# One hybrid transformer block: SSM, three attention branches, gated merge, FFN

A Trainium2 kernel in Tile, and a series of changes to it. Each change is traced through the code, then its result is given.

The kernel runs one block over 256 tokens, with the weights packed into `A["w"]` in the order that `stream()` gives. `fetch` brings a piece into a `raw` buffer, and `piece` splits it into `hi` and `lo` float32r parts on the scalar and vector engines; `three` combines them into matmul terms that accumulate in PSUM. Activations, branch outputs, gates and FFN results share 21 SBUF slots of tag `s`, while short-lived tiles rotate through the tags of the pool `wk`. Relative-bias rows and cumulative sums pass through the DRAM tiles `erow` and `cumrow`, from which `rows2` reads them back onto 128 partitions. Tile accesses order the engines, and a manual NoSync dependency in `group` keeps accumulation groups of one PSUM bank in turn.

## The inputs

The reference program's inputs, by name, type and shape:

~~~text
x: float32 [1, 256, 1024]
w_in: float32 [1, 1024, 9488]
conv_w: float32 [1, 4, 1024]
conv_b: float32 [1, 1024]
dt_bias: float32 [1, 8]
a_log: float32 [1, 8]
d_skip: float32 [1, 8]
ssm_norm_w: float32 [1, 512]
forget_bias: float32 [1, 8]
sinks: float32 [1, 8]
rel_bias: float32 [32, 16]
w_branch: float32 [1, 4, 512, 1024]
w_out: float32 [1, 1024, 1024]
norm_mix: float32 [1, 1024]
norm_ffn: float32 [1, 1024]
w_ffn_gate: float32 [1, 1024, 2816]
w_ffn_up: float32 [1, 1024, 2816]
w_ffn_down: float32 [1, 2816, 1024]
norm_final: float32 [1024]
~~~

## The kernel

This version passes the check below.

~~~python
import numpy as np
from contextlib import ExitStack
import concourse.bass as bass
import concourse.tile as tile
from concourse import mybir
from concourse._compat import with_exitstack
F32 = mybir.dt.float32
F32R = mybir.dt.float32r
AF = mybir.ActivationFunctionType
ALU = mybir.AluOpType
PSUM = bass.MemoryType.PSUM
NEG = -1.0e30
BIG = 3.0e38
EPS = 1e-6
Z0, XS0, BM0, CM0, DT0 = 0, 512, 1024, 1280, 1536
BQ0, BK0, BV0 = 1544, 2056, 2568
CQ0, CK0, CV0, CF0 = 3080, 3592, 4104, 4616
DQ0, DK0, DV0, G0 = 4624, 5136, 5264, 5392
WMAX = 2048
def rng(a, n):
    return list(range(a, a + n))
def in_proj_pieces():
    dq = [c for j in range(4) for h in (j, 4 + j) for c in rng(DQ0 + 64 * h, 64)]
    out = [("n0", rng(DT0, 8) + rng(CF0, 8) + rng(DV0, 128))]
    out += [("xbc%d" % j, rng(XS0 + 512 + 256 * j, 256)) for j in range(2)]
    out += [("xbc%d" % (2 + j), rng(XS0 + 256 * j, 256)) for j in range(2)]
    out += [("z%d" % j, rng(Z0 + 256 * j, 256)) for j in range(2)]
    out += [("qkB%d" % j, rng(BQ0 + 128 * j, 128) + rng(BK0 + 128 * j, 128)) for j in range(4)]
    out += [("vB%d" % j, rng(BV0 + 256 * j, 256)) for j in range(2)]
    out += [("qkC%d" % j, rng(CQ0 + 128 * j, 128) + rng(CK0 + 128 * j, 128)) for j in range(4)]
    out += [("vC%d" % j, rng(CV0 + 256 * j, 256)) for j in range(2)]
    out += [("kD", rng(DK0, 128))]
    out += [("qD%d" % j, dq[256 * j : 256 * j + 256]) for j in range(2)]
    out += [("g%d" % j, rng(G0 + 256 * j, 256)) for j in range(16)]
    return out
def stream():
    names = [n for n, _ in in_proj_pieces()]
    g = lambda b: ["g%d" % (4 * b + i) for i in range(4)]
    w = lambda b: ["wb%d%d" % (b, i) for i in range(2)]
    names = names[: names.index("g0")] + g(0) + g(1) + w(0) + g(2) + w(1) + g(3) + w(2) + w(3)
    names += ["wo%d%d" % (k, n) for k in range(2) for n in range(2)]
    return names + ["gu%d" % i for i in range(22)] + ["dn%d" % i for i in range(11)]
@with_exitstack
def hybrid_block_kernel(ctx: ExitStack, tc: tile.TileContext, A, out):
    nc = tc.nc
    pe, act, dve, pool = nc.tensor, nc.scalar, nc.vector, nc.gpsimd
    wp = ctx.enter_context(tc.tile_pool(name="wp", bufs=1))
    sp = ctx.enter_context(tc.tile_pool(name="sp", bufs=1))
    cp = ctx.enter_context(tc.tile_pool(name="cp", bufs=1))
    wk = ctx.enter_context(tc.tile_pool(name="wk", bufs=1))
    dr = ctx.enter_context(tc.tile_pool(name="dr", bufs=1, space=bass.MemoryType.DRAM))
    ps = ctx.enter_context(tc.tile_pool(name="ps", bufs=1, space=PSUM))
    def slot(name, shape=(128, 4, 256), dt=F32):
        return sp.tile(list(shape), dt, tag="s", name=name, bufs=21)
    def const(name, shape, dt=F32):
        return cp.tile(shape, dt, tag=name, name=name, bufs=1)
    WORK = {"w2": 6, "w1": 4, "sp": 2, "pp": 2, "pt": 3, "ff": 2, "rows": 3, "nm": 4, "sm": 4, "rs": 4, "esk": 4}
    def work(name, shape, tag, dt=F32):
        return wk.tile(shape, dt, tag=tag, name=name, bufs=WORK[tag])
    def acc(name, shape=(128, 512)):
        return ps.tile(list(shape), F32, tag="acc", name=name, bufs=4)
    def att(name, shape=(128, 512)):
        return ps.tile(list(shape), F32, tag="att", name=name, bufs=4)
    def flat(t):
        return t.rearrange("p a b -> p (a b)")
    def group(o, terms, after=None):
        n = len(terms)
        i = None
        for j, (l, r) in enumerate(terms):
            i = pe.matmul(o, l, r, start=j == 0, stop=j == n - 1)
            if j == 0 and after is not None:
                tc.add_manual_dep(i.ins, after.ins.name,
                                  mybir.DependencyInfo(mybir.DependencyClass.NoSync, mybir.DependencyReason.DATA),
                                  reason="accumulation groups of one bank in turn")
        return i
    def three(w, x, ks, wt):
        (wh, wl), (xh, xl) = w, x
        t = []
        for k in ks:
            t += [(wh(k), xh(k)), (wh(k), xl(k))]
        t += [(wl(k), xh(k)) for k in ks]
        return t if wt else [(b, a) for a, b in t]
    names = stream()
    sizes = {n: 8 * len(c) for n, c in in_proj_pieces()}
    woff = {}
    o_ = 0
    for n in names:
        woff[n] = o_
        o_ += 128 * sizes.get(n, WMAX)
    def fetch(name, cuts=1):
        n = sizes.get(name, WMAX)
        raw = wp.tile([128, WMAX], F32, tag="raw", name="raw_" + name, bufs=3)
        step = n // cuts
        for c in range(cuts):
            src = bass.AP(tensor=A["w"].tensor, offset=woff[name] + c * step, ap=[[n, 128], [1, step]])
            nc.sync.dma_start(raw[:, c * step : c * step + step], src)
        return raw
    def piece(name, cuts=1):
        n = sizes.get(name, WMAX)
        raw = fetch(name, cuts)
        hi = wp.tile([128, WMAX], F32R, tag="hi", name="hi_" + name, bufs=3)
        lo = wp.tile([128, WMAX], F32R, tag="lo", name="lo_" + name, bufs=3)
        step = n // max(cuts, 2)
        for a in range(0, n, step):
            b = a + step
            act.activation(hi[:, a:b], raw[:, a:b], AF.Copy)
            dve.tensor_tensor(lo[:, a:b], raw[:, a:b], hi[:, a:b].bitcast(F32), ALU.subtract)
        return hi, lo
    def cut(t, kk, n):
        return t[:, : kk * n].rearrange("p (k n) -> p k n", k=kk)
    nm_mix = const("nm_mix", [128, 8])
    act.dma_start(nm_mix, A["norm_mix"])
    xT = [slot("xT%d" % i) for i in range(2)]
    for c in range(4):
        nc.sync.dma_start(xT[c // 2][:, 2 * (c % 2) : 2 * (c % 2) + 2, :], A["xT"][:, 2 * c : 2 * c + 2, :])
    xn = [slot("xn%d" % t, (128, 1024)) for t in range(2)]
    for t in range(2):
        act.dma_start(xn[t], A["x"][128 * t : 128 * t + 128, :])
    def load(name, shape):
        t = const(name, shape)
        pool.dma_start(t, A[name])
        return t
    def row_bcast(name, n):
        t = const(name, [128, n])
        pool.dma_start(t, bass.AP(tensor=A[name].tensor, offset=0, ap=[[0, 128], [1, n]]))
        return t
    ident = load("ident", [128, 128])
    dtfb = row_bcast("dtfb", 16)
    alog = row_bcast("a_log", 8)
    taps = load("taps", [128, 8, 5])
    cumu = load("cumu", [128, 256])
    smask = load("smask", [128, 256])
    dsk = load("dsk", [128, 4])
    snw = load("ssm_norm_w", [128, 4])
    tab = const("tab", [33, 16])
    pool.memset(tab[32:33, :], 1.0)
    pool.dma_start(tab[0:32, :], A["rel_bias"])
    oneh = slot("oneh", (33, 2, 384))
    pool.dma_start(oneh, A["oneh"])
    amask = load("amask", [128, 384])
    sink = row_bcast("sinks", 8)
    nm_ffn = load("norm_ffn", [128, 8])
    ones = const("ones", [128, 128])
    pool.memset(ones, 1.0)
    mhalf = const("mhalf", [128, 2])
    pool.memset(mhalf, -0.5)
    xh = [slot("xh%d" % i, dt=F32R) for i in range(2)]
    xl = [slot("xl%d" % i, dt=F32R) for i in range(2)]
    for k in range(8):
        i, j = k // 4, k % 4
        v = xT[i][:, j, :]
        dve.tensor_scalar(v, v, nm_mix[:, k : k + 1], None, ALU.mult)
        act.activation(xh[i][:, j, :], v, AF.Copy)
        dve.tensor_tensor(xl[i][:, j, :], v, xh[i][:, j, :].bitcast(F32), ALU.subtract)
    def rms(name, ss, width):
        n = ss.shape[-1]
        ms = const(name + "_ms", [128, n])
        dve.tensor_scalar(ms, ss, 1.0 / width, EPS, ALU.mult, ALU.add)
        r = const(name, [128, n])
        pool.tensor_tensor(r, ms, mhalf[:, :n], ALU.pow)
        return r
    def rms_row(name, r):
        dg = work(name + "_dg", [128, 2, 128], "w1")
        p = att(name + "_row", [128, 2, 128])
        for t in range(2):
            dve.tensor_scalar(dg[:, t, :], ident, r[:, t : t + 1], None, ALU.mult)
        last = None
        for t in range(2):
            last = group(p[:, t, :], [(ones, dg[:, t, :])], last)
        return flat(p)
    ss1 = const("ss1", [128, 2])
    for t in range(2):
        act.activation(xn[t], xn[t], AF.Square, accum_out=ss1[:, t : t + 1])
    r1 = rms("r1", ss1, 1024)
    r1n = const("r1n", [128, 2])
    dve.tensor_scalar(r1n, r1, -1.0, None, ALU.mult)
    r1h = const("r1h", [128, 2])
    dve.tensor_scalar(r1h, r1, 0.5, None, ALU.mult)
    prow = rms_row("r1", r1)
    rb = const("rb", [128, 3, 256])
    for i, f in enumerate((0.125, 1.0, 0.5)):
        act.activation(rb[:, i, :], prow, AF.Copy, scale=f)
    erow = dr.tile([16, 384], F32, name="erow")
    def bias_rows():
        for i in range(2):
            p = att("e%d" % i, [128, 384])
            pe.matmul(p[0:8, :], tab[:, 8 * i : 8 * i + 8], oneh[:, i, :], start=True, stop=True)
            es = work("es%d" % i, [8, 384], "w2")
            act.activation(es, p[0:8, :], AF.Copy)
            pool.dma_start(erow[8 * i : 8 * i + 8, :], es)
    def tok(t):
        return slice(128 * t, 128 * t + 128)
    def nat_piece(name, hi, lo):
        p = acc(name, [128, 2, 256])
        hb, lb = cut(hi, 8, 256), cut(lo, 8, 256)
        last = None
        for t in range(2):
            last = group(p[:, t, :], three((lambda k: hb[:, k, :], lambda k: lb[:, k, :]),
                                           (lambda k: xh[k // 4][:, k % 4, tok(t)],
                                            lambda k: xl[k // 4][:, k % 4, tok(t)]), range(8), False), last)
        return p
    def tr_piece(name, hi, lo, n=256, x=None, banks=None):
        h, l = x or (xh, xl)
        p = acc(name, [128, n // 128, 256]) if banks is None else None
        hb, lb = cut(hi, 8, n), cut(lo, 8, n)
        last = None
        for j in range(n // 128):
            js = tok(j)
            o = p[:, j, :] if banks is None else banks[j]
            last = group(o, three((lambda k: hb[:, k, js], lambda k: lb[:, k, js]),
                                  (lambda k: h[k // 4][:, k % 4, :], lambda k: l[k // 4][:, k % 4, :]),
                                  range(8), True), last if banks is None else None)
        return p
    def rb2(i):
        return rb[:, i : i + 1, :].broadcast_to([128, 2, 256])
    vD = const("vD", [128, 2, 128])
    dtf = const("dtf", [128, 2, 16])
    cumrow = dr.tile([16, 256], F32, name="cumrow")
    cumn = const("cumn", [128, 2, 16])
    dt = const("dt", [128, 2, 16])
    def first_piece():
        w = cut(fetch("n0", 4), 8, 144)
        p = acc("n0", [128, 2, 144])
        last = None
        for t in range(2):
            last = group(p[:, t, :], [(xT[k // 4][:, k % 4, tok(t)], w[:, k, :]) for k in range(8)], last)
        for t in range(2):
            dve.scalar_tensor_tensor(dtf[:, t, 0:8], p[:, t, 0:8], r1[:, t : t + 1], dtfb[:, 0:8], ALU.mult, ALU.add)
            dve.scalar_tensor_tensor(dtf[:, t, 8:16], p[:, t, 8:16], r1n[:, t : t + 1], dtfb[:, 8:16],
                                     ALU.mult, ALU.subtract)
            act.activation(vD[:, t, :], p[:, t, 16:144], AF.Copy, scale=r1[:, t : t + 1])
        softplus_cums()
    def softplus_cums():
        u = dtf
        ab = const("sp_abs", [128, 2, 16])
        act.activation(ab, u, AF.Abs)
        e = const("sp_e", [128, 2, 16])
        act.activation(e, ab, AF.Exp, scale=-1.0)
        d = const("sp_d", [128, 2, 16])
        dve.tensor_scalar(d, e, 2.0, None, ALU.add)
        dve.reciprocal(d, d)
        s = const("sp_s", [128, 2, 16])
        dve.tensor_tensor(s, e, d, ALU.mult)
        t = const("sp_t", [128, 2, 16])
        dve.tensor_tensor(t, s, s, ALU.mult)
        p = const("sp_p", [128, 2, 16])
        dve.tensor_scalar(p, t, 1.0 / 19.0, None, ALU.mult)
        fl = lambda a: a.rearrange("p a b -> p (a b)")
        for c in range(8, 0, -1):
            dve.scalar_tensor_tensor(fl(p), fl(p), 1.0 / (2 * c + 1), fl(t), ALU.add, ALU.mult)
        dve.tensor_scalar(s, s, 2.0, None, ALU.mult)
        dve.scalar_tensor_tensor(fl(p), fl(p), 1.0, fl(s), ALU.add, ALU.mult)
        dve.scalar_tensor_tensor(fl(dt), fl(u), 0.0, fl(p), ALU.max, ALU.add)
        ea = const("ea", [128, 8])
        act.activation(ea, alog, AF.Exp)
        av = const("av", [128, 2, 16])
        for h in range(2):
            dve.scalar_tensor_tensor(av[:, h, 0:8], dt[:, h, 0:8], -1.0, ea, ALU.mult, ALU.mult)
        dve.tensor_copy(av[:, :, 8:16], dt[:, :, 8:16])
        p1 = att("cum_n", [128, 2, 16])
        last = group(p1[:, 0, :], [(cumu[:, 0:128], av[:, 0, :])])
        group(p1[:, 1, :], [(cumu[:, 128:256], av[:, 0, :]), (cumu[:, 0:128], av[:, 1, :])], last)
        dve.tensor_copy(cumn, p1)
        p2 = att("cum_t", [128, 256])
        pe.matmul(p2[0:16, :], av[:, 0, :], cumu, start=True, stop=False)
        pe.matmul(p2[0:16, 128:256], av[:, 1, :], cumu[:, 0:128], start=False, stop=True)
        ct = const("cum_ts", [16, 256])
        act.activation(ct, p2[0:16, :], AF.Copy)
        pool.dma_start(cumrow, ct)
    def rows2(name, src, width, r0, step, off, pstep):
        t = work(name, [128, 2, 256], "rows")
        pool.dma_start(t, bass.AP(tensor=src.tensor, offset=src.offset + r0 * width + off,
                                  ap=[[pstep, 128], [step * width, 2], [1, 256]]))
        return t
    tapsh = const("tapsh", [128, 8, 5])
    dve.tensor_scalar(tapsh, taps, 0.5, None, ALU.mult)
    bc = [slot("bc%d" % i, (128, 2, 256)) for i in range(2)]
    xs = slot("xs")
    zs = slot("zs")
    xc = slot("xc", (128, 2, 512))
    cbs = slot("cbs", (128, 2, 384))
    sqa = slot("sqa")
    yh, yl = {}, {}
    def new_y(br):
        yh[br], yl[br] = slot("yh" + br, dt=F32R), slot("yl" + br, dt=F32R)
    new_y("A")
    def half_silu(o, h, name):
        th = work(name, [128, 2, 256], "w2")
        act.activation(th, h, AF.Tanh)
        dve.scalar_tensor_tensor(flat(o), flat(th), 1.0, flat(h), ALU.add, ALU.mult)
    def conv(i, p):
        u = work("cu%d" % i, [128, 2, 259], "w2")
        dve.memset(u[:, :, 0:3], 0.0)
        dve.tensor_tensor(u[:, :, 3:259], p, rb2(1), ALU.mult)
        c = work("cc%d" % i, [128, 2, 256], "w2")
        for j in range(2):
            g = (2 * i + j + 4) % 8
            dve.tensor_scalar(c[:, j, :], u[:, j, 0:256], tapsh[:, g, 0:1], tapsh[:, g, 4:5], ALU.mult, ALU.add)
            for k in range(1, 4):
                dve.scalar_tensor_tensor(c[:, j, :], u[:, j, k : k + 256], tapsh[:, g, k : k + 1], c[:, j, :],
                                         ALU.mult, ALU.add)
        half_silu(bc[i] if i < 2 else xs[:, 2 * i - 4 : 2 * i - 2, :], c, "ct%d" % i)
    def silu_z(i, p):
        zh = work("zh%d" % i, [128, 2, 256], "w2")
        dve.tensor_tensor(zh, p, rb2(2), ALU.mult)
        half_silu(zs[:, 2 * i : 2 * i + 2, :], zh, "zt%d" % i)
    def cb_products():
        for g in range(2):
            p = att("cb%d" % g, [128, 384])
            pe.matmul(p[:, 0:256], bc[0][:, g, 0:128], bc[1][:, g, :], start=True, stop=True)
            pe.matmul(p[:, 256:384], bc[0][:, g, 128:256], bc[1][:, g, 128:256], start=True, stop=True)
            act.activation(cbs[:, g, :], p, AF.Copy)
    def xc_tiles(i):
        for c in (2 * i, 2 * i + 1):
            p = att("xct%d" % c, [128, 2, 128])
            for t in range(2):
                pe.transpose(p[:, t, :], xs[:, c, tok(t)], ident)
            for t in range(2):
                dve.tensor_tensor(xc[:, t, tok(c)].rearrange("p (h d) -> p h d", h=2),
                                  p[:, t, :].rearrange("p (h d) -> p h d", h=2),
                                  dt[:, t, 2 * c : 2 * c + 2].unsqueeze(2).broadcast_to([128, 2, 64]), ALU.mult)
    def pv(y, vs, ps_):
        for i in range(2):
            pe.matmul(y[64 * i : 64 * i + 64, :], vs[i][0], ps_[i][:, 0:256], start=True, stop=False)
        for i in range(2):
            pe.matmul(y[64 * i : 64 * i + 64, 128:256], vs[i][1], ps_[i][:, 256:384], start=False, stop=True)
    def vpair(v, c0, c1):
        return [[v[:, t, 64 * c : 64 * c + 64] for t in range(2)] for c in (c0, c1)]
    def ssd_pair(j):
        ac = rows2("ac%d" % j, cumrow, 256, 2 * j, 1, 0, 0)
        ws = []
        for i in range(2):
            h = 2 * j + i
            d = work("dec%d" % h, [128, 384], "sp")
            dve.scalar_tensor_tensor(d[:, 0:256], ac[:, i, :], cumn[:, 0, h : h + 1], smask, ALU.subtract, ALU.min)
            dve.scalar_tensor_tensor(d[:, 256:384], ac[:, i, 128:256], cumn[:, 1, h : h + 1], smask[:, 0:128],
                                     ALU.subtract, ALU.min)
            e = work("dex%d" % h, [128, 384], "pp")
            act.activation(e, d, AF.Exp)
            w = work("dw%d" % h, [128, 384], "pt")
            dve.tensor_tensor(w, e, cbs[:, j // 2, :], ALU.mult)
            ws.append(w)
        y = att("ya%d" % j, [128, 256])
        pv(y, vpair(xc, 2 * j, 2 * j + 1), ws)
        t = work("yd%d" % j, [128, 256], "w1")
        dve.scalar_tensor_tensor(t, xs[:, j, :], dsk[:, j : j + 1], y, ALU.mult, ALU.add)
        dve.tensor_tensor(t, t, zs[:, j, :], ALU.mult)
        act.activation(sqa[:, j, :], t, AF.Square)
        s = snw[:, j : j + 1]
        act.activation(yh["A"][:, j, :], t, AF.Copy, scale=s)
        dve.scalar_tensor_tensor(yl["A"][:, j, :], t, s, yh["A"][:, j, :].bitcast(F32), ALU.mult, ALU.subtract)
    def ssd_norm():
        p = att("ssa", [128, 2])
        last = None
        for t in range(2):
            last = group(p[:, t : t + 1], [(sqa[:, j, tok(t)], ones[:, 0:1]) for j in range(4)], last)
        return rms("ra", p, 512)
    def att_pair(br, j, heads, q, k, vs, addend, sinks=None):
        sts = []
        for i in range(2):
            hs = slice(64 * i, 64 * i + 64)
            nm_ = "%s%d" % (br, heads[i])
            s = att("s" + nm_, [128, 384])
            pe.matmul(s[:, 0:128], q[hs, 0:128], k[hs, 0:128], start=True, stop=True)
            pe.matmul(s[:, 128:384], q[hs, 128:256], k[hs, 0:256], start=True, stop=True)
            a0, a1 = addend(i)
            neg = work("sp" + nm_, [128, 384], "sp")
            nm = work("nm" + nm_, [128, 2], "nm")
            init = BIG if sinks is None else sinks[:, heads[i] : heads[i] + 1]
            dve.tensor_tensor_reduce(out=neg[:, 0:128], in0=s[:, 0:128], in1=a0, scale=-1.0, scalar=init,
                                     op0=ALU.add, op1=ALU.min, accum_out=nm[:, 0:1])
            dve.tensor_tensor_reduce(out=neg[:, 128:384], in0=s[:, 128:384], in1=a1, scale=-1.0, scalar=init,
                                     op0=ALU.add, op1=ALU.min, accum_out=nm[:, 1:2])
            p = work("p" + nm_, [128, 384], "pp")
            sm = work("sm" + nm_, [128, 2], "sm")
            act.activation(p[:, 0:128], neg[:, 0:128], AF.Exp, bias=nm[:, 0:1], scale=-1.0, accum_out=sm[:, 0:1])
            act.activation(p[:, 128:384], neg[:, 128:384], AF.Exp, bias=nm[:, 1:2], scale=-1.0, accum_out=sm[:, 1:2])
            if sinks is not None:
                es = work("es" + nm_, [128, 2], "esk")
                act.activation(es, nm, AF.Exp, bias=sink[:, heads[i] : heads[i] + 1])
                dve.tensor_tensor(sm, sm, es, ALU.add)
            r = work("r" + nm_, [128, 2], "rs")
            dve.reciprocal(r, sm)
            dve.tensor_scalar(p[:, 0:128], p[:, 0:128], r[:, 0:1], None, ALU.mult)
            dve.tensor_scalar(p[:, 128:384], p[:, 128:384], r[:, 1:2], None, ALU.mult)
            pt = att("pt" + nm_, [128, 384])
            for c in range(3):
                pe.transpose(pt[:, tok(c)], p[:, tok(c)], ident)
            pts = work("pts" + nm_, [128, 384], "pt")
            act.activation(pts, pt, AF.Copy)
            sts.append(pts)
        y = att("y%s%d" % (br, j), [128, 256])
        pv(y, vs, sts)
        act.activation(yh[br][:, j, :], y, AF.Copy)
        dve.tensor_tensor(yl[br][:, j, :], y, yh[br][:, j, :].bitcast(F32), ALU.subtract)
    def qk_pair(br, j):
        t = qk[br, j // 2]
        return t[:, 2 * (j % 2), :], t[:, 2 * (j % 2) + 1, :]
    def moba():
        new_y("B")
        for j in range(4):
            bt = rows2("bB%d" % j, erow, 384, 2 * j, 1, 0, 1)
            att_pair("B", j, (2 * j, 2 * j + 1), *qk_pair("B", j), vpair(v["B"], 2 * j, 2 * j + 1),
                     lambda i: (bt[:, i, 127::-1], bt[:, i, ::-1]))
    def fox():
        new_y("C")
        for j in range(4):
            cr = rows2("cr%d" % j, cumrow, 256, 8 + 2 * j, 1, 0, 0)
            def addend(i):
                h = 8 + 2 * j + i
                f = work("f%d" % h, [128, 384], "ff")
                dve.scalar_tensor_tensor(f[:, 0:128], cr[:, i, 0:128], cumn[:, 0, h : h + 1], amask[:, 0:128],
                                         ALU.subtract, ALU.add)
                dve.scalar_tensor_tensor(f[:, 128:384], cr[:, i, :], cumn[:, 1, h : h + 1], amask[:, 128:384],
                                         ALU.subtract, ALU.add)
                return f[:, 0:128], f[:, 128:384]
            att_pair("C", j, (2 * j, 2 * j + 1), *qk_pair("C", j), vpair(v["C"], 2 * j, 2 * j + 1), addend)
    nsink = const("nsink", [128, 8])
    dve.tensor_scalar(nsink, sink, -1.0, None, ALU.mult)
    def swa():
        new_y("D")
        for j in range(4):
            bt = rows2("bD%d" % j, erow, 384, 8 + j, 4, 0, 1)
            att_pair("D", j, (j, 4 + j), qD[:, j, :], kD[:, 0, :], vpair(vD, 0, 1),
                     lambda i: (bt[:, i, 127::-1], bt[:, i, ::-1]), nsink)
    qk, v, gates, mg = {}, {}, {}, {}
    kD = const("kD", [128, 1, 256])
    mth, mtl = [None, None], [None, None]
    def branch_out(b, nh):
        br = "ABCD"[b]
        hi, lo = piece("wb%d%d" % (b, nh))
        hb, lb = cut(hi, 4, 512), cut(lo, 4, 512)
        ns = slice(512 * nh, 512 * nh + 512)
        for t in range(2):
            p = acc("pb%d%d%d" % (b, nh, t))
            group(p, three((lambda k: hb[:, k, :], lambda k: lb[:, k, :]),
                           (lambda k: yh[br][:, k, tok(t)], lambda k: yl[br][:, k, tok(t)]), range(4), False))
            if b == 0:
                if nh == 0:
                    mg[t] = slot("mg%d" % t, (128, 1024))
                dve.scalar_tensor_tensor(mg[t][:, ns], gates[b, t][:, ns], 1.0, p, ALU.add, ALU.mult)
                continue
            m = mg[t][:, ns]
            tmp = work("gp%d%d%d" % (b, nh, t), [128, 512], "w2")
            dve.scalar_tensor_tensor(tmp, gates[b, t][:, ns], 1.0, p, ALU.add, ALU.mult)
            if b == 1:
                dve.scalar_tensor_tensor(m, m, ra[:, t : t + 1], tmp, ALU.mult, ALU.add)
            else:
                dve.tensor_tensor(m, m, tmp, ALU.add)
        if b < 3:
            return
        mth[nh], mtl[nh] = slot("mth%d" % nh, dt=F32R), slot("mtl%d" % nh, dt=F32R)
        for kp in range(2):
            k0 = 2 * kp
            tp = att("mt%d%d" % (nh, kp), [128, 2, 256])
            for i in range(2):
                for t in range(2):
                    pe.transpose(tp[:, i, tok(t)], mg[t][:, 512 * nh + 128 * (k0 + i) :][:, 0:128], ident)
            h_ = flat(mth[nh][:, k0 : k0 + 2, :])
            act.activation(h_, flat(tp), AF.Copy, scale=0.5)
            dve.scalar_tensor_tensor(flat(mtl[nh][:, k0 : k0 + 2, :]), flat(tp), 0.5, h_.bitcast(F32),
                                     ALU.mult, ALU.subtract)
    for name in names[: names.index("wo00")]:
        if name == "n0":
            first_piece()
            continue
        if name[:2] == "wb":
            branch_out(int(name[2]), int(name[3]))
            continue
        hi, lo = piece(name, 2 if name == "xbc0" else 1)
        i = int(name[-1]) if name != "kD" else 0
        if name[0] in "vg":
            p = nat_piece(name, hi, lo)
            for t in range(2):
                if name[0] == "v":
                    if i == 0 and t == 0:
                        v[name[1]] = slot(name, (128, 2, 512))
                    act.activation(v[name[1]][:, t, 256 * i : 256 * i + 256], p[:, t, :], AF.Copy,
                                   scale=r1[:, t : t + 1])
                else:
                    b, c = int(name[1:]) // 4, int(name[1:]) % 4
                    if c == 0:
                        gates[b, t] = slot("gate%d%d" % (b, t), (128, 1024))
                    act.activation(gates[b, t][:, 256 * c : 256 * c + 256], p[:, t, :], AF.Tanh,
                                   scale=r1h[:, t : t + 1])
        elif name[:3] == "xbc":
            conv(i, tr_piece(name, hi, lo))
            if i == 1:
                cb_products()
            elif i >= 2:
                xc_tiles(i - 2)
        elif name[0] == "z":
            silu_z(i, tr_piece(name, hi, lo))
            ssd_pair(2 * i)
            ssd_pair(2 * i + 1)
            if i == 1:
                ra = ssd_norm()
                bias_rows()
        elif name[:2] == "qk":
            br = name[2]
            if i % 2 == 0:
                qk[br, i // 2] = slot(name)
            dve.tensor_tensor(qk[br, i // 2][:, 2 * (i % 2) : 2 * (i % 2) + 2, :], tr_piece(name, hi, lo),
                              rb[:, 0:2, :], ALU.mult)
        elif name == "kD":
            dve.tensor_tensor(kD, tr_piece(name, hi, lo, 128), rb[:, 1:2, :], ALU.mult)
        else:
            if i == 0:
                qD = slot("qD")
            dve.tensor_tensor(qD[:, 2 * i : 2 * i + 2, :], tr_piece(name, hi, lo), rb2(0), ALU.mult)
        if name == "vB1":
            moba()
        elif name == "vC1":
            fox()
        elif name == "qD1":
            swa()
    xT2 = [slot("xTr%d" % i) for i in range(2)]
    for i in range(2):
        pool.dma_start(xT2[i], A["xT"][:, 4 * i : 4 * i + 4, :])
    x2T = [slot("x2T%d" % i) for i in range(2)]
    x2h = [slot("x2h%d" % i, dt=F32R) for i in range(2)]
    x2l = [slot("x2l%d" % i, dt=F32R) for i in range(2)]
    po = [acc("po%d" % n, [128, 256]) if n < 4 else att("po%d" % n, [128, 256]) for n in range(8)]
    for kh in range(2):
        for ng in range(2):
            hi, lo = piece("wo%d%d" % (kh, ng))
            hb, lb = cut(hi, 4, 512), cut(lo, 4, 512)
            for n in range(4):
                terms = three((lambda k: hb[:, k, tok(n)], lambda k: lb[:, k, tok(n)]),
                              (lambda k: mth[kh][:, k, :], lambda k: mtl[kh][:, k, :]), range(4), True)
                m = 4 * ng + n
                for i, (l, r) in enumerate(terms):
                    pe.matmul(po[m], l, r, start=kh == 0 and i == 0, stop=kh == 1 and i == len(terms) - 1)
                if kh == 1:
                    s = nm_ffn[:, m : m + 1]
                    dve.tensor_tensor(x2T[ng][:, n, :], po[m], xT2[ng][:, n, :], ALU.add)
                    act.activation(x2h[ng][:, n, :], x2T[ng][:, n, :], AF.Copy, scale=s)
                    dve.scalar_tensor_tensor(x2l[ng][:, n, :], x2T[ng][:, n, :], s, x2h[ng][:, n, :].bitcast(F32),
                                             ALU.mult, ALU.subtract)
    x2n = [slot("x2n%d" % t, (128, 1024)) for t in range(2)]
    ss2 = const("ss2", [128, 2, 2])
    rb2b = const("rb2b", [128, 1, 256])
    def second_norm():
        for t in range(2):
            for nh in range(2):
                p = att("x2n%d%d" % (t, nh), [128, 4, 128])
                for k in range(4):
                    pe.transpose(p[:, k, :], x2T[nh][:, k, tok(t)], ident)
                act.activation(x2n[t][:, 512 * nh : 512 * nh + 512], flat(p), AF.Copy)
                junk = work("sq2_%d%d" % (t, nh), [128, 512], "w2")
                act.activation(junk, flat(p), AF.Square, accum_out=ss2[:, t, nh : nh + 1])
        ss2s = const("ss2s", [128, 2])
        dve.tensor_tensor(ss2s, ss2[:, :, 0], ss2[:, :, 1], ALU.add)
        r2 = rms("r2", ss2s, 1024)
        act.activation(rb2b[:, 0, :], rms_row("r2", r2), AF.Copy)
    ah = [slot("ah%d" % i, dt=F32R) for i in range(6)]
    al = [slot("al%d" % i, dt=F32R) for i in range(6)]
    second_norm()
    for f in range(22):
        hi, lo = piece("gu%d" % f)
        p = tr_piece("gu%d" % f, hi, lo, x=(x2h, x2l))
        s = work("gs%d" % f, [128, 2, 256], "w2")
        dve.tensor_tensor(s, p, rb2b.broadcast_to([128, 2, 256]), ALU.mult)
        sg = work("sg%d" % f, [128, 256], "w1")
        act.activation(sg, s[:, 0, :], AF.Silu)
        a = work("aa%d" % f, [128, 256], "w1")
        dve.tensor_tensor(a, sg, s[:, 1, :], ALU.mult)
        h_ = ah[f // 4][:, f % 4, :]
        act.activation(h_, a, AF.Copy)
        dve.tensor_tensor(al[f // 4][:, f % 4, :], a, h_.bitcast(F32), ALU.subtract)
    nm_fin = slot("nm_fin", (128, 1024))
    pool.dma_start(nm_fin, bass.AP(tensor=A["norm_final"].tensor, offset=0, ap=[[0, 128], [1, 1024]]))
    pd = {(t, nh): att("pd%d%d" % (t, nh)) for t in range(2) for nh in range(2)}
    for c in range(11):
        hi, lo = piece("dn%d" % c)
        hb, lb = cut(hi, 2, 1024), cut(lo, 2, 1024)
        for t in range(2):
            for nh in range(2):
                ns = slice(512 * nh, 512 * nh + 512)
                terms = three((lambda k: hb[:, k, ns], lambda k: lb[:, k, ns]),
                              (lambda k: ah[(2 * c + k) // 4][:, (2 * c + k) % 4, tok(t)],
                               lambda k: al[(2 * c + k) // 4][:, (2 * c + k) % 4, tok(t)]), range(2), False)
                for i, (l, r) in enumerate(terms):
                    pe.matmul(pd[t, nh], l, r, start=c == 0 and i == 0, stop=c == 10 and i == len(terms) - 1)
    for t in range(2):
        y = x2n[t]
        o = slot("out%d" % t, (128, 1024))
        ss3 = const("ss3_%d" % t, [128, 2])
        for nh in range(2):
            ns = slice(512 * nh, 512 * nh + 512)
            dve.tensor_tensor(y[:, ns], pd[t, nh], y[:, ns], ALU.add)
            junk = work("sq3_%d%d" % (t, nh), [128, 512], "w2")
            act.activation(junk, y[:, ns], AF.Square, accum_out=ss3[:, nh : nh + 1])
        s3 = const("s3_%d" % t, [128, 1])
        dve.tensor_tensor(s3, ss3[:, 0:1], ss3[:, 1:2], ALU.add)
        r3 = rms("r3_%d" % t, s3, 1024)
        for nh in range(2):
            ns = slice(512 * nh, 512 * nh + 512)
            dve.scalar_tensor_tensor(o[:, ns], y[:, ns], r3, nm_fin[:, ns], ALU.mult, ALU.mult)
            nc.sync.dma_start(out[tok(t), ns], o[:, ns])
def rel_buckets():
    d = np.arange(256)
    f = np.maximum(d, 1).astype(np.float32)
    large = 16 + (np.log(f / np.float32(16)) / np.float32(np.log(64.0)) * np.float32(16)).astype(np.int32)
    return np.where(d < 16, d, np.minimum(large, 31))
def shape_constants():
    p = np.arange(128)
    tri = p[:, None] <= p[None, :]
    c = {"ident": np.eye(128, dtype=np.float32)}
    c["cumu"] = np.concatenate([tri.astype(np.float32), np.ones((128, 128), np.float32)], 1)
    c["smask"] = np.concatenate([np.where(tri, BIG, NEG), np.full((128, 128), BIG)], 1).astype(np.float32)
    am = np.where(p[:, None] >= p[None, :], 0.0, NEG)
    c["amask"] = np.concatenate([am, np.zeros((128, 128)), am], 1).astype(np.float32)
    oh = np.zeros((33, 2, 384), np.float32)
    b = rel_buckets()
    for j in range(384):
        dist = j - 127
        for i, far in enumerate((256, 128)):
            if 0 <= dist < far:
                oh[b[dist], i, j] = 1.0
            else:
                oh[32, i, j] = NEG
    c["oneh"] = oh
    return c
def layout(inputs):
    f = {k: np.asarray(v) for k, v in inputs.items()}
    x = np.ascontiguousarray(f["x"][0])
    a = {"x": x, "xT": np.ascontiguousarray(x.T.reshape(8, 128, 256).transpose(1, 0, 2))}
    def pk(w):
        k = w.shape[0] // 128
        return w.reshape(k, 128, -1).transpose(1, 0, 2).reshape(-1)
    w_in, wo = f["w_in"][0], f["w_out"][0]
    wg, wu, wd = f["w_ffn_gate"][0], f["w_ffn_up"][0], f["w_ffn_down"][0]
    ps = {n: w_in[:, cols] for n, cols in in_proj_pieces()}
    for b in range(4):
        wb = f["w_branch"][0, b]
        if b == 3:
            wb = wb.reshape(2, 4, 64, 1024).transpose(1, 0, 2, 3).reshape(512, 1024)
        ps.update({"wb%d%d" % (b, n): wb[:, 512 * n : 512 * n + 512] for n in range(2)})
    ps.update({"wo%d%d" % (k, n): wo[512 * k : 512 * k + 512, 512 * n : 512 * n + 512]
               for k in range(2) for n in range(2)})
    for i in range(22):
        c = slice(128 * i, 128 * i + 128)
        ps["gu%d" % i] = np.concatenate([wg[:, c], wu[:, c]], 1)
    ps.update({"dn%d" % i: wd[256 * i : 256 * i + 256] for i in range(11)})
    a["w"] = np.concatenate([pk(ps[n]) for n in stream()])
    def chan(v, n):
        return np.ascontiguousarray(v.reshape(n, 128).T)
    a["norm_mix"], a["norm_ffn"] = chan(f["norm_mix"][0], 8), chan(f["norm_ffn"][0], 8)
    a["norm_final"] = f["norm_final"]
    cw = np.concatenate([f["conv_w"][0], f["conv_b"]], 0)
    a["taps"] = np.ascontiguousarray(cw.reshape(5, 8, 128).transpose(2, 1, 0))
    a["dtfb"] = np.concatenate([f["dt_bias"][0], f["forget_bias"][0]])
    a["a_log"], a["sinks"] = f["a_log"][0], f["sinks"][0]
    a["dsk"] = chan(np.repeat(f["d_skip"][0], 64), 4)
    a["ssm_norm_w"] = chan(f["ssm_norm_w"][0], 4)
    a["rel_bias"] = f["rel_bias"]
    a.update(shape_constants())
    return {k: np.ascontiguousarray(v) for k, v in a.items()}
def kernel(**inputs):
    import concourse.bacc as _bacc
    import concourse.tile as _tile
    from concourse.bass_utils import run_bass_kernel_spmd as _run
    arrays = layout(inputs)
    nc = _bacc.Bacc("TRN2", target_bir_lowering=False, num_devices=1)
    A = {k: nc.dram_tensor("in_%s_dram" % k, v.shape, F32, kind="ExternalInput").ap() for k, v in arrays.items()}
    out = nc.dram_tensor("out_0_dram", (256, 1024), F32, kind="ExternalOutput").ap()
    with _tile.TileContext(nc) as tc:
        hybrid_block_kernel(tc, A, out)
    r = _run(nc, [{"in_%s_dram" % k: v for k, v in arrays.items()}], core_ids=[0])
    return r.results[0]["out_0_dram"].reshape(1, 256, 1024)
~~~

## The check

Each version is built for the chip and then run in the instruction-level simulator with its race detector on. The run must end, and the outputs must be finite and agree with the reference within bounds. A version can fail by a data race (a PSUM bank conflict among them), a semaphore race, a deadlock, NaN or inf, wrong values, a read of memory that it has not written, or a refusal by the build. The simulator fills memory that was never written with NaN and refuses most reads of bytes that still belong to an earlier tile. Tile gives a tile its slot at its first write; tiles of one tag take their slots in the order in which the code first writes them, while other ready work may be reordered; a deadlock over slots is found when the kernel is built.

## Change 1, to the kernel above

This one passes the check and is taken as given; some later changes start from it.

~~~diff
--- before.py
+++ after.py
@@ -63,6 +63,11 @@
         return ps.tile(list(shape), F32, tag="att", name=name, bufs=4)
     def flat(t):
         return t.rearrange("p a b -> p (a b)")
+    def order(a, b):
+        if a is not None:
+            tc.add_manual_dep(a.ins if hasattr(a, "ins") else a, b.ins.name if hasattr(b, "ins") else b.name,
+                              mybir.DependencyInfo(mybir.DependencyClass.NoSync, mybir.DependencyReason.DATA),
+                              reason="accumulation groups of one bank in turn")
     def group(o, terms, after=None):
         n = len(terms)
         i = None
~~~

## Change 2, on top of change 1

~~~diff
--- before.py
+++ after.py
@@ -404,9 +404,9 @@
     def moba():
         new_y("B")
         for j in range(4):
-            bt = rows2("bB%d" % j, erow, 384, 2 * j, 1, 0, 1)
+            bt = rows2("bB%d" % j, erow, 384, 2 * j, 1, 127, -1)
             att_pair("B", j, (2 * j, 2 * j + 1), *qk_pair("B", j), vpair(v["B"], 2 * j, 2 * j + 1),
-                     lambda i: (bt[:, i, 127::-1], bt[:, i, ::-1]))
+                     lambda i: (bt[:, i, 128:256], bt[:, i, :]))
     def fox():
         new_y("C")
         for j in range(4):
@@ -425,9 +425,9 @@
     def swa():
         new_y("D")
         for j in range(4):
-            bt = rows2("bD%d" % j, erow, 384, 8 + j, 4, 0, 1)
+            bt = rows2("bD%d" % j, erow, 384, 8 + j, 4, 127, -1)
             att_pair("D", j, (j, 4 + j), qD[:, j, :], kD[:, 0, :], vpair(vD, 0, 1),
-                     lambda i: (bt[:, i, 127::-1], bt[:, i, ::-1]), nsink)
+                     lambda i: (bt[:, i, 128:256], bt[:, i, :]), nsink)
     qk, v, gates, mg = {}, {}, {}, {}
     kD = const("kD", [128, 1, 256])
     mth, mtl = [None, None], [None, None]
@@ -619,7 +619,7 @@
     oh = np.zeros((33, 2, 384), np.float32)
     b = rel_buckets()
     for j in range(384):
-        dist = j - 127
+        dist = 255 - j
         for i, far in enumerate((256, 128)):
             if 0 <= dist < far:
                 oh[b[dist], i, j] = 1.0
~~~

The change stores the relative-bias rows in reversed distance order in `oneh`, and has `moba` and `swa` read `erow` with partition step -1 and forward column slices. Two things are to be checked: whether each element of `bt` passed as an addend carries the distance its query and key require, and whether the `rows2` reads from offset 127 with step -1 stay inside each 384-wide `erow` row.

With `dist = 255 - j`, element j of an `erow` row holds distance 255 - j. `rows2` builds `ap=[[pstep, 128], [step * width, 2], [1, 256]]` from offset 127 with `pstep` -1, so `bt[p, i, c]` is element 127 - p + c, distance 128 + p - c. The second score block has query 128 + p and key c and takes `bt[:, i, :]`, which matches. The first takes `bt[:, i, 128:256]`, which gives p - c. Both addends are right in `moba` and `swa`.

The lowest element read is 127 - 127 + 0 = 0 and the highest is 127 - 0 + 255 = 382, so each read stays inside its row of 384.

What decides is the sign of the step. `erow` is a DRAM tile, and the `pool.dma_start` in `rows2` now reads it through a pattern whose first dim is `[-1, 128]`. The compiler lets a DMA step backwards through DRAM only in a dim after dim 0. The first such DMA, traced by `moba`, cannot be compiled.

Verdict: the build refuses it.

Result: the version was refused by the build.

~~~text
ValueError: I-1181: neuron-cc cannot compile the DMA traced at kernel.py:277. Its source access pattern on erow_164 is [[-1, 128], [384, 2], [1, 256]] ([step, count] in elements, after Bass reshaped it to match the other side), starting at element 127. Dim 0 has a step of -1, and only a later dim may step backwards through DRAM. Issue one DMA for each step of dim 0, or copy in forward order and reorder afterwards (a matmul with a flipped identity reverses the partitions of finite values).
  line 675, in kernel: r = _run(nc, [{"in_%s_dram" % k: v for k, v in arrays.items()}], core_ids=[0])
~~~

## Change 3, to the kernel above

~~~diff
--- before.py
+++ after.py
@@ -106,19 +106,27 @@
             act.activation(hi[:, a:b], raw[:, a:b], AF.Copy)
             dve.tensor_tensor(lo[:, a:b], raw[:, a:b], hi[:, a:b].bitcast(F32), ALU.subtract)
         return hi, lo
+    ahead = {}
+    AHEAD = 2
+    def take(name):
+        i = names.index(name)
+        for n in names[i : i + 1 + AHEAD]:
+            if n not in ahead:
+                ahead[n] = piece(n, 4 if n == "xbc0" else 1)
+        return ahead[name]
     def cut(t, kk, n):
         return t[:, : kk * n].rearrange("p (k n) -> p k n", k=kk)
     nm_mix = const("nm_mix", [128, 8])
     act.dma_start(nm_mix, A["norm_mix"])
     xT = [slot("xT%d" % i) for i in range(2)]
+    w0 = wp.tile([128, WMAX], F32, tag="raw", name="raw_n0", bufs=3)
     for c in range(4):
         nc.sync.dma_start(xT[c // 2][:, 2 * (c % 2) : 2 * (c % 2) + 2, :], A["xT"][:, 2 * c : 2 * c + 2, :])
-    xn = [slot("xn%d" % t, (128, 1024)) for t in range(2)]
-    for t in range(2):
-        act.dma_start(xn[t], A["x"][128 * t : 128 * t + 128, :])
-    def load(name, shape):
+        src = bass.AP(tensor=A["w"].tensor, offset=woff["n0"] + c * 288, ap=[[1152, 128], [1, 288]])
+        nc.sync.dma_start(w0[:, 288 * c : 288 * c + 288], src)
+    def load(name, shape, eng=None):
         t = const(name, shape)
-        pool.dma_start(t, A[name])
+        (eng or pool).dma_start(t, A[name])
         return t
     def row_bcast(name, n):
         t = const(name, [128, n])
@@ -146,12 +154,16 @@
     pool.memset(mhalf, -0.5)
     xh = [slot("xh%d" % i, dt=F32R) for i in range(2)]
     xl = [slot("xl%d" % i, dt=F32R) for i in range(2)]
+    xw = [slot("xw%d" % i) for i in range(2)]
+    xq = [slot("xq%d" % i) for i in range(2)]
     for k in range(8):
         i, j = k // 4, k % 4
-        v = xT[i][:, j, :]
-        dve.tensor_scalar(v, v, nm_mix[:, k : k + 1], None, ALU.mult)
-        act.activation(xh[i][:, j, :], v, AF.Copy)
-        dve.tensor_tensor(xl[i][:, j, :], v, xh[i][:, j, :].bitcast(F32), ALU.subtract)
+        dve.tensor_scalar(xw[i][:, j, :], xT[i][:, j, :], nm_mix[:, k : k + 1], None, ALU.mult)
+    for c in range(4):
+        i, j = c // 2, slice(2 * (c % 2), 2 * (c % 2) + 2)
+        act.activation(xh[i][:, j, :], xw[i][:, j, :], AF.Copy)
+        dve.tensor_tensor(xl[i][:, j, :], xw[i][:, j, :], xh[i][:, j, :].bitcast(F32), ALU.subtract)
+        act.activation(xq[i][:, j, :], xT[i][:, j, :], AF.Square)
     def rms(name, ss, width):
         n = ss.shape[-1]
         ms = const(name + "_ms", [128, n])
@@ -168,10 +180,12 @@
         for t in range(2):
             last = group(p[:, t, :], [(ones, dg[:, t, :])], last)
         return flat(p)
-    ss1 = const("ss1", [128, 2])
+    pss = att("ss1", [128, 2])
+    last = None
     for t in range(2):
-        act.activation(xn[t], xn[t], AF.Square, accum_out=ss1[:, t : t + 1])
-    r1 = rms("r1", ss1, 1024)
+        last = group(pss[:, t : t + 1], [(xq[k // 4][:, k % 4, 128 * t : 128 * t + 128], ones[:, 0:1]) for k in range(8)],
+                     last)
+    r1 = rms("r1", pss, 1024)
     r1n = const("r1n", [128, 2])
     dve.tensor_scalar(r1n, r1, -1.0, None, ALU.mult)
     r1h = const("r1h", [128, 2])
@@ -219,11 +233,11 @@
     cumn = const("cumn", [128, 2, 16])
     dt = const("dt", [128, 2, 16])
     def first_piece():
-        w = cut(fetch("n0", 4), 8, 144)
+        w = cut(w0, 8, 144)
         p = acc("n0", [128, 2, 144])
         last = None
         for t in range(2):
-            last = group(p[:, t, :], [(xT[k // 4][:, k % 4, tok(t)], w[:, k, :]) for k in range(8)], last)
+            last = group(p[:, t, :], [(xw[k // 4][:, k % 4, tok(t)], w[:, k, :]) for k in range(8)], last)
         for t in range(2):
             dve.scalar_tensor_tensor(dtf[:, t, 0:8], p[:, t, 0:8], r1[:, t : t + 1], dtfb[:, 0:8], ALU.mult, ALU.add)
             dve.scalar_tensor_tensor(dtf[:, t, 8:16], p[:, t, 8:16], r1n[:, t : t + 1], dtfb[:, 8:16],
@@ -428,7 +442,7 @@
     mth, mtl = [None, None], [None, None]
     def branch_out(b, nh):
         br = "ABCD"[b]
-        hi, lo = piece("wb%d%d" % (b, nh))
+        hi, lo = take("wb%d%d" % (b, nh))
         hb, lb = cut(hi, 4, 512), cut(lo, 4, 512)
         ns = slice(512 * nh, 512 * nh + 512)
         for t in range(2):
@@ -467,7 +481,7 @@
         if name[:2] == "wb":
             branch_out(int(name[2]), int(name[3]))
             continue
-        hi, lo = piece(name, 2 if name == "xbc0" else 1)
+        hi, lo = take(name)
         i = int(name[-1]) if name != "kD" else 0
         if name[0] in "vg":
             p = nat_piece(name, hi, lo)
@@ -523,7 +537,7 @@
     po = [acc("po%d" % n, [128, 256]) if n < 4 else att("po%d" % n, [128, 256]) for n in range(8)]
     for kh in range(2):
         for ng in range(2):
-            hi, lo = piece("wo%d%d" % (kh, ng))
+            hi, lo = take("wo%d%d" % (kh, ng))
             hb, lb = cut(hi, 4, 512), cut(lo, 4, 512)
             for n in range(4):
                 terms = three((lambda k: hb[:, k, tok(n)], lambda k: lb[:, k, tok(n)]),
@@ -557,7 +571,7 @@
     al = [slot("al%d" % i, dt=F32R) for i in range(6)]
     second_norm()
     for f in range(22):
-        hi, lo = piece("gu%d" % f)
+        hi, lo = take("gu%d" % f)
         p = tr_piece("gu%d" % f, hi, lo, x=(x2h, x2l))
         s = work("gs%d" % f, [128, 2, 256], "w2")
         dve.tensor_tensor(s, p, rb2b.broadcast_to([128, 2, 256]), ALU.mult)
@@ -572,7 +586,7 @@
     pool.dma_start(nm_fin, bass.AP(tensor=A["norm_final"].tensor, offset=0, ap=[[0, 128], [1, 1024]]))
     pd = {(t, nh): att("pd%d%d" % (t, nh)) for t in range(2) for nh in range(2)}
     for c in range(11):
-        hi, lo = piece("dn%d" % c)
+        hi, lo = take("dn%d" % c)
         hb, lb = cut(hi, 2, 1024), cut(lo, 2, 1024)
         for t in range(2):
             for nh in range(2):
~~~

The change prepares weight pieces two ahead through `take`, loads `n0` early into `w0`, keeps weighted activations in `xw`, and sums squares from `xq` on the tensor engine. Two things are to be checked: whether each piece made ahead gets one of three `hi` and `lo` buffers whose readers all precede it in the code, and whether the 21 slots of tag `s` suffice with `xw` and `xq` added.

`take` makes names i, i+1 and i+2, and the loops call it in the order of `stream()`. After the first call, the only new piece that call i can make is i+2. The three `hi` and three `lo` buffers then hold i, i+1 and i+2, so piece i+2 inherits from i-1, whose matmuls were traced before call i. Of the three `raw` buffers, `xbc2` inherits the one of `w0`, which `first_piece` reads before any `take`.

The first tiles of tag `s` are `xT`, `xw`, `xh`, `xl` and `xq`, two each, and `oneh`: 11. `bc` (two), `cbs`, `xs`, `xc`, `zs`, `sqa`, `yhA` and `ylA` make 20, which fit without any release. Later peaks are 18: at `wb00` four of `xh` and `xl`, eight branch outputs, four gates and two `mg`; in the `gu` loop six of `x2h`, `x2l` and `x2n` and twelve of `ah` and `al`.

`xw` carries the `nm_mix` scaling, and `xq` squares the unscaled `xT`. Eight matmuls against `ones[:, 0:1]` sum 8 × 128 = 1024 features, the width given to `rms`.

Verdict: it passes the check.

Result: the version passed the check.

## Change 4, on top of change 1

~~~diff
--- before.py
+++ after.py
@@ -51,7 +51,7 @@
     dr = ctx.enter_context(tc.tile_pool(name="dr", bufs=1, space=bass.MemoryType.DRAM))
     ps = ctx.enter_context(tc.tile_pool(name="ps", bufs=1, space=PSUM))
     def slot(name, shape=(128, 4, 256), dt=F32):
-        return sp.tile(list(shape), dt, tag="s", name=name, bufs=21)
+        return sp.tile(list(shape), dt, tag="s", name=name, bufs=22)
     def const(name, shape, dt=F32):
         return cp.tile(shape, dt, tag=name, name=name, bufs=1)
     WORK = {"w2": 6, "w1": 4, "sp": 2, "pp": 2, "pt": 3, "ff": 2, "rows": 3, "nm": 4, "sm": 4, "rs": 4, "esk": 4}
@@ -73,10 +73,8 @@
         i = None
         for j, (l, r) in enumerate(terms):
             i = pe.matmul(o, l, r, start=j == 0, stop=j == n - 1)
-            if j == 0 and after is not None:
-                tc.add_manual_dep(i.ins, after.ins.name,
-                                  mybir.DependencyInfo(mybir.DependencyClass.NoSync, mybir.DependencyReason.DATA),
-                                  reason="accumulation groups of one bank in turn")
+            if j == 0:
+                order(after, i)
         return i
     def three(w, x, ks, wt):
         (wh, wl), (xh, xl) = w, x
@@ -404,9 +402,9 @@
     def moba():
         new_y("B")
         for j in range(4):
-            bt = rows2("bB%d" % j, erow, 384, 2 * j, 1, 0, 1)
+            bt = rows2("bB%d" % j, erow, 384, 2 * j, 1, 127, -1)
             att_pair("B", j, (2 * j, 2 * j + 1), *qk_pair("B", j), vpair(v["B"], 2 * j, 2 * j + 1),
-                     lambda i: (bt[:, i, 127::-1], bt[:, i, ::-1]))
+                     lambda i: (bt[:, i, 128:256], bt[:, i, :]))
     def fox():
         new_y("C")
         for j in range(4):
@@ -619,7 +617,7 @@
     oh = np.zeros((33, 2, 384), np.float32)
     b = rel_buckets()
     for j in range(384):
-        dist = j - 127
+        dist = 255 - j
         for i, far in enumerate((256, 128)):
             if 0 <= dist < far:
                 oh[b[dist], i, j] = 1.0
~~~

The change gives tag `s` 22 slots, routes the dependency in `group` through `order(after, i)`, reverses `oneh`, and changes the `erow` read in `moba`. Two things are to be checked: whether `order` passes `tc.add_manual_dep` its two instructions in the roles that make the later group follow the earlier, and whether `moba` and `swa` both read `erow` in the distance order that `oneh` now gives it.

`group` passed `tc.add_manual_dep` the pair `i.ins, after.ins.name`, the later matmul first. `order(after, i)` binds `a` to `after` and passes `after.ins` with the name of `i`. The roles are swapped: the earlier group's last matmul must follow the later group's `start=True`.

`erow` element j now holds distance 255 - j. `moba` reads it to match, but `swa` still reads element p + 127 - c for query p and key c: distance 128 - p + c instead of p - c. Both faults act in scheduling or the run; the step of -1 in DRAM dim 0 of `moba`, which the compiler rejects, reaches it in `_run`.

The pools are laid out earlier, as `hybrid_block_kernel` is traced. Per partition `wp` takes 9 × 8 KiB, `sp` now 22 × 4 KiB and `cp` 14 KiB: 174. The Trainium skill's page "SBUF — State Buffer" gives about 208, so 34 remain. `wk` needs 36.2: `w2` 12.2, `rows` 6, `pt` 4.5, `w1` 4, `sp`, `pp` and `ff` 3 each, the rest 0.5. It does not fit.

Verdict: the build refuses it.

Result: the version was refused by the build.

~~~text
ValueError: Not enough space for pool "wk" with 36.1875 kb per partition, max_allocated=0 in MemoryType.SB. There was 33.78125 kb per partition left
  Pool allocated at kernel.py:50
  line 672, in kernel: hybrid_block_kernel(tc, A, out)
~~~

## Change 5, on top of change 1

~~~diff
--- before.py
+++ after.py
@@ -51,7 +51,7 @@
     dr = ctx.enter_context(tc.tile_pool(name="dr", bufs=1, space=bass.MemoryType.DRAM))
     ps = ctx.enter_context(tc.tile_pool(name="ps", bufs=1, space=PSUM))
     def slot(name, shape=(128, 4, 256), dt=F32):
-        return sp.tile(list(shape), dt, tag="s", name=name, bufs=21)
+        return sp.tile(list(shape), dt, tag="s", name=name, bufs=22)
     def const(name, shape, dt=F32):
         return cp.tile(shape, dt, tag=name, name=name, bufs=1)
     WORK = {"w2": 6, "w1": 4, "sp": 2, "pp": 2, "pt": 3, "ff": 2, "rows": 3, "nm": 4, "sm": 4, "rs": 4, "esk": 4}
@@ -404,9 +404,9 @@
     def moba():
         new_y("B")
         for j in range(4):
-            bt = rows2("bB%d" % j, erow, 384, 2 * j, 1, 0, 1)
+            bt = rows2("bB%d" % j, erow, 384, 2 * j, 1, 127, -1)
             att_pair("B", j, (2 * j, 2 * j + 1), *qk_pair("B", j), vpair(v["B"], 2 * j, 2 * j + 1),
-                     lambda i: (bt[:, i, 127::-1], bt[:, i, ::-1]))
+                     lambda i: (bt[:, i, 128:256], bt[:, i, :]))
     def fox():
         new_y("C")
         for j in range(4):
@@ -619,7 +619,7 @@
     oh = np.zeros((33, 2, 384), np.float32)
     b = rel_buckets()
     for j in range(384):
-        dist = j - 127
+        dist = 255 - j
         for i, far in enumerate((256, 128)):
             if 0 <= dist < far:
                 oh[b[dist], i, j] = 1.0
~~~

The change raises the slots of tag `s` from 21 to 22, reverses the distance order in `oneh`, and makes `moba` read `erow` with partition step -1 and forward slices. Two things are to be checked: whether every reader of `erow`, `swa` included, uses the distance order that `oneh` now produces, and whether SBUF has room for the added slot beside the other pools.

Under the new `oneh`, `erow` element j holds distance 255 - j. `moba` reads element 127 - p + c, distance 128 + p - c, which its two slices need. `swa` keeps offset 0, step 1 and reversed slices: it reads element p + 127 - c, distance 128 - p + c where p - c is needed. That fault spoils values, and only a run shows it. The step of -1 in DRAM dim 0, which the compiler rejects, reaches it in `_run`.

Pool space is settled before either, as `hybrid_block_kernel` is traced. Per partition, `wp` holds three tags of 3 × 8 KiB, 72 KiB. `sp` now holds 22 × 4 = 88 KiB, and the constants of `cp` take 14 KiB. The Trainium skill's page "SBUF — State Buffer" gives about 208 KiB usable, which leaves 34.

`wk` needs 6 × 2080 bytes for `w2`, sized by the 2 × 259 tile of `conv`, then 6144 for `rows`, 4608 for `pt`, 4096 for `w1`, 3072 each for `sp`, `pp` and `ff`, and 512 for the rest: 37056 bytes, 36.2 KiB. The pool has no room.

Verdict: the build refuses it.

Result: the version was refused by the build.

~~~text
ValueError: Not enough space for pool "wk" with 36.1875 kb per partition, max_allocated=0 in MemoryType.SB. There was 33.78125 kb per partition left
  Pool allocated at kernel.py:50
  line 674, in kernel: hybrid_block_kernel(tc, A, out)
~~~

## Change 6, on top of change 3

~~~diff
--- before.py
+++ after.py
@@ -571,7 +571,7 @@
     al = [slot("al%d" % i, dt=F32R) for i in range(6)]
     second_norm()
     for f in range(22):
-        hi, lo = take("gu%d" % f)
+        hi, lo = piece("gu%d" % f)
         p = tr_piece("gu%d" % f, hi, lo, x=(x2h, x2l))
         s = work("gs%d" % f, [128, 2, 256], "w2")
         dve.tensor_tensor(s, p, rb2b.broadcast_to([128, 2, 256]), ALU.mult)
@@ -586,7 +586,7 @@
     pool.dma_start(nm_fin, bass.AP(tensor=A["norm_final"].tensor, offset=0, ap=[[0, 128], [1, 1024]]))
     pd = {(t, nh): att("pd%d%d" % (t, nh)) for t in range(2) for nh in range(2)}
     for c in range(11):
-        hi, lo = take("dn%d" % c)
+        hi, lo = piece("dn%d" % c)
         hb, lb = cut(hi, 2, 1024), cut(lo, 2, 1024)
         for t in range(2):
             for nh in range(2):
~~~

The change has the `gu` and `dn` loops call `piece` directly, while the earlier loops still go through `take`. Two things are to be checked: whether the `raw`, `hi` and `lo` buffers of the `gu` pieces that `take` prepares during the `wo` loop are released for the tiles that follow, and whether each `piece` call in those loops yields the weights its matmuls expect.

`take("wo10")` reaches `gu0` and `take("wo11")` reaches `gu1`, so two pieces are prepared that no matmul reads. In `piece`, `raw` is read by the copy into `hi` and by the subtraction into `lo`, `hi` is read by that subtraction, and `lo` is only written. A tile is released after all its accesses, writes included, so these six tiles become free once both halves of 1024 columns are done. When the loop calls `piece("gu0")`, every access to the pieces made before it, `wo11` and the two unread ones included, is already traced.

`fetch` takes its source from `woff[name]`, and `sizes.get(name, WMAX)` is 2048 for every `gu` and `dn` name. A second fetch of `gu0` therefore brings the same 128 × 2048 block. The returned `hi, lo` are read in the same iteration, cut as 8 × 256 for `gu` and 2 × 1024 for `dn`, both 2048 columns. When each later piece is made, every access to the pieces before it is already traced.

Verdict: it passes the check.

Result: the version passed the check.
